# A change to a kernel

A Trainium2 kernel in raw Bass. Each change is traced through the code before it is run; then its result is given, and at the end why.

## The inputs

From the reference program:

~~~python
D_MODEL = 1024
BATCH = 1
SEQ = 512
DEPTH = 2
N_EVEN = (DEPTH + 1) // 2
N_ODD = DEPTH // 2
NORM_EPS = 1e-6
D_FF = 4 * D_MODEL
LRU_WIDTH = D_MODEL // 2
LRU_BLOCKS = 8
LRU_BLOCK = LRU_WIDTH // LRU_BLOCKS
CONV_WIDTH = 4
LRU_C = 8.0
RWKV_WIDTH = D_MODEL // 2
RWKV_HEAD = 64
RWKV_HEADS = RWKV_WIDTH // RWKV_HEAD
DECAY_LORA = 64
AAA_LORA = 64
GATE_LORA = 128
RWKV_LN_EPS = 64e-5
RWKV_COLS = 3 * RWKV_WIDTH + DECAY_LORA + AAA_LORA + GATE_LORA
AB_IN = 2 * LRU_WIDTH + RWKV_COLS
RET_HEADS = 4
RET_QK = D_MODEL
RET_V = 2 * D_MODEL
RET_DK = RET_QK // RET_HEADS
RET_DV = RET_V // RET_HEADS
RET_CHUNK = 128
RET_EPS = 1e-6
ROPE_BASE = 10000.0
RET_IN = 2 * RET_QK + 2 * RET_V
kernel_name = "hybrid_rglru_rwkv7_retention_trunk"
~~~

The reference program's inputs, by name, type and shape:

~~~text
x: float32 [1, 512, 1024]
norm_mix_pre: float32 [2, 1024]
norm_mix_post: float32 [2, 1024]
norm_ffn_pre: float32 [2, 1024]
norm_ffn_post: float32 [2, 1024]
ffn_w_in: float32 [2, 1024, 4096]
ffn_w_out: float32 [2, 4096, 1024]
ab_w_in: float32 [1, 1024, 2816]
ab_w_out: float32 [1, 1024, 1024]
lru_conv_w: float32 [1, 4, 512]
lru_conv_b: float32 [1, 512]
lru_wa: float32 [1, 8, 64, 64]
lru_ba: float32 [1, 512]
lru_wx: float32 [1, 8, 64, 64]
lru_bx: float32 [1, 512]
lru_lambda: float32 [1, 512]
rwkv_mu: float32 [1, 1792]
rwkv_w0: float32 [1, 512]
rwkv_w2: float32 [1, 64, 512]
rwkv_a0: float32 [1, 512]
rwkv_a2: float32 [1, 64, 512]
rwkv_g2: float32 [1, 128, 512]
rwkv_k_k: float32 [1, 512]
rwkv_k_a: float32 [1, 512]
rwkv_r_k: float32 [1, 512]
rwkv_ln_w: float32 [1, 512]
rwkv_ln_b: float32 [1, 512]
ret_w_in: float32 [1, 1024, 6144]
ret_w_out: float32 [1, 2048, 1024]
~~~

## The kernel

This version passes the check below. Parts that the changes do not touch are left out, as marked.

~~~python
from contextlib import ExitStack
import numpy as np
import concourse.bass as bass
from concourse import mybir
F32 = mybir.dt.float32
F32R = mybir.dt.float32r
ALU = mybir.AluOpType
ACT = mybir.ActivationFunctionType
P = 128
D = 1024
T = 512
KT = D // P
TT = T // P
FF = 4 * D
EPS = 1e-6
C = 64
# ... lines 17 to 20 left out
EXP_HALF = float(np.exp(-0.5))
RET_HEADS = 4
RET_DV = 512
CHUNK = 2048
RING = 3
QUARTERS = 4
# ... lines 27 to 30 left out
AG_CHUNKS = [in_chunk(pair) + 2 for pair in range(PAIRS)]
FFN0_CHUNK = 17
RET_CHUNK0 = FFN0_CHUNK + 8 * QUARTERS
# ... lines 34 to 40 stand in the diff
V_MIX = V_LAM + PAIRS
V_ONE = V_MIX + 3 * PAIRS
NVEC = V_ONE + 1
# ... lines 44 to 52 left out
R_COS, R_SIN, R_DECAY = 0, T, 2 * T
NRET = 2 * T + RET_HEADS * T
# ... lines 55 to 74 left out
SERIES_OF = {name: (group, k, len(names.split())) for group, names in SERIES.items()
# ... lines 76 to 84 left out
    for at, r, k in ((K_D16T, col, row), (K_D16, row, col)):
# ... lines 86 to 101 left out
class Count:
    def __init__(self):
        self.n = [0] * 8
    def next(self, b):
        self.n[b] += 1
        return self.n[b]
    def now(self, b):
        return self.n[b]
def trunk_kernel(nc, x, weights, pairs, vectors, const, ret_const, last_gain, out):
    with ExitStack() as ctx:
        def sb(name, cols, dt=F32):
            return ctx.enter_context(nc.sbuf_tensor(name, [P] + (cols if isinstance(cols, list) else [cols]), dt))
        sems = {}
        def S(name):
            name = SERIES_OF.get(name, (name,))[0]
            if name not in sems:
                sems[name] = ctx.enter_context(nc.semaphore(name))
            return sems[name]
        def nth(name, n):
            if name not in SERIES_OF:
                return S(name), n
            _, place, size = SERIES_OF[name]
# ... lines 124 to 127 left out
        fT = nc.alloc_sbuf_tensor_at("fT", [P, TT, D], F32, offset=f_at)
# ... lines 129 to 132 left out
        raw, WL, WH = [], [], []
        for i in range(RING):
            at = ring + i * 8 * CHUNK
# ... lines 136 to 142 left out
        pre_root, pre_rstd, post_root, post_rstd = (small[:, i, :] for i in range(4))
# ... lines 144 to 149 left out
        class Place:
            def __init__(self, at=start):
                self.at = at
            def __call__(self, name, cols, dt=F32):
                cols = cols if isinstance(cols, list) else [cols]
                t = nc.alloc_sbuf_tensor_at(name, [P] + cols, dt, offset=self.at)
                self.at += (int(np.prod(cols)) * 4 + 31) // 32 * 32
                assert self.at <= start + ARENA, (name, self.at - start)
# ... lines 158 to 161 left out
        NORM = norm.at
# ... lines 163 to 174 left out
        BDa, BDx = ab("BDa", P), ab("BDx", P)
        kkm, kkroot, kkinv, lnroot, lninv, PC = (ab(n, 8) for n in
                                                 ("kkm", "kkroot", "kkinv", "lnroot", "lninv", "PC"))
# ... lines 178 to 184 stand in the diff
        re = Place(NORM)
        qkH, qkL, qk, BH, BL, yv = ([] for _ in range(6))
        for i in range(2):
            at = re.at
            over = Place(at)
            qH, kH = over(f"qH{i}", [2, T], F32R), over(f"kH{i}", [2, T], F32R)
            qL, kL = over(f"qL{i}", [2, T], F32R), over(f"kL{i}", [2, T], F32R)
            over = Place(at + 16 * T)
# ... lines 193 to 197 left out
            yv.append(nc.alloc_sbuf_tensor_at(f"yv{i}", [P, 4, T], F32, offset=re.at))
            BL.append(re(f"BL{i}", [4, T], F32R))
        VH = re("VH", [TT, T], F32R)
        VL = nc.alloc_sbuf_tensor_at("VL", [P, TT, T], F32R, offset=start + 16 * T)
        SC_AT, NSC = [0, 512, 896, 1152], 1280
        SH = re("SH", NSC, F32R)
        Sc = nc.alloc_sbuf_tensor_at("Sc", [P, NSC], F32, offset=re.at)
        SL = re("SL", NSC, F32R)
        rc = re("rc", NRET)
        ysq = hn
        twin = [ctx.enter_context(nc.psum_tensor(f"bank{2 * i}", [P, 2 * T], F32)) for i in range(4)]
        bank = [twin[i // 2][:, i % 2 * T:(i % 2 + 1) * T] for i in range(8)]
# ... lines 210 to 216 left out
        A = [(AH[:, kt, :], AL[:, kt, :]) for kt in range(KT)]
# ... lines 218 to 222 left out
        def gain(layer, kind, kt):
            i = V_NORM + (layer * 4 + kind) * KT + kt
            return vec[:, i:i + 1]
        def pv(q, pair):
# ... lines 227 to 232 stand in the diff
        def second_half_hi(act, c):
            act.wait_ge(S(f"raw_loaded{c}"), 16)
            nc.scalar.activation(WH[c][:, CHUNK // 2:], raw[c][:, CHUNK // 2:], ACT.Copy).then_inc(S("w_hi"), 1)
        def first_half_lo(dve, c):
            dve.wait_ge(S("half_hi"), c + 1)
            nc.vector.tensor_tensor(WL[c][:, :CHUNK // 2], raw[c][:, :CHUNK // 2], WH[c][:, :CHUNK // 2],
                                    ALU.subtract).then_inc(S("half_lo"), 1)
        def second_half_lo(dve, c):
            dve.wait_ge(S("w_hi"), c + 1)
            nc.vector.tensor_tensor(WL[c][:, CHUNK // 2:], raw[c][:, CHUNK // 2:], WH[c][:, CHUNK // 2:],
                                    ALU.subtract).then_inc(S("w_lo"), 1)
        def split_hi(act, c):
            if c < ALL_CHUNKS:
                i, n = c % RING, size(c)
                act.wait_ge(S(f"raw_loaded{i}"), c // RING * 16 + 16)
                nc.scalar.activation(WH[i][:, :n], raw[i][:, :n], ACT.Copy).then_inc(S("w_hi"), 1)
        def split_lo(dve, c):
            if c < ALL_CHUNKS:
                i, n = c % RING, size(c)
                dve.wait_ge(S("w_hi"), c + 1)
                nc.vector.tensor_tensor(WL[i][:, :n], raw[i][:, :n], WH[i][:, :n], ALU.subtract).then_inc(S("w_lo"), 1)
        def chunk_ready(pe, c):
            pe.wait_ge(S("w_lo"), c + 1)
# ... lines 256 to 260 left out
        def units(pe, use, banks, ws, xs, left=0, tile_ready=None, part=None):
            for b in banks if part is None or part[0] == 0 else ():
                n = use.next(b)
                if n > 1:
                    pe.wait_ge(S(f"acc_free{b}"), n - 1)
            for k, (xh, xl) in enumerate(xs):
# ... lines 267 to 270 left out
                for b, w in zip(banks, ws):
                    wh, wl = w[k]
                    first = k == (part[0] if part else 0) and b == banks[0]
                    mm = pe.matmul(bank[b][:], wh, xh, start=(k == 0), stop=False)
                    if first and left > 0:
                        mm.then_inc(S("chunk_left"), 1)
                    mm = pe.matmul(bank[b][:], wh, xl, start=False, stop=False)
                    if first and left > 1:
                        mm.then_inc(S("chunk_left"), 1)
                    mm = pe.matmul(bank[b][:], wl, xh, start=False, stop=(k == len(xs) - 1))
                    if k == len(xs) - 1:
                        mm.then_inc(S(f"acc_full{b}"), 1)
# ... lines 283 to 347 left out
        def x_low(dve, m, layer, kind, kt):
            dve.wait_ge(S("x_hi"), m * KT + kt + 1)
            nc.vector.scalar_tensor_tensor(XL[:, kt, :], h[:, kt, :], gain(layer, kind, kt), XH[:, kt, :],
                                           ALU.mult, ALU.subtract).then_inc(S("x_lo"), 1)
        def pre_sums_dve(dve, m):
            for i in range(3):
# ... lines 354 to 356 left out
                nc.vector.tensor_tensor(sum_a, sum_a if i else sq[:, 0, :], sq[:, 2 * i + 2, :],
                                        ALU.add).then_inc(S("hsq_sum_a"), 1)
        def pre_sums_pool(pool, m):
            for i in range(3):
# ... lines 361 to 363 left out
                nc.gpsimd.tensor_tensor(sum_b, sum_b if i else sq[:, 1, :], sq[:, 2 * i + 3, :],
                                        ALU.add).then_inc(S("hsq_sum_b"), 1)
# ... lines 366 to 368 left out
        def post_sum_pool(pool, m):
            for i in range(3):
# ... lines 371 to 373 left out
                nc.gpsimd.tensor_tensor(sum_a, sum_a if i else sq[:, 0, :], sq[:, 2 * i + 2, :],
                                        ALU.add).then_inc(S("fsq_sum_a"), 1)
        def post_sum_dve(dve, m, i):
# ... lines 377 to 379 left out
            nc.vector.tensor_tensor(sum_b, sum_b if i else sq[:, 1, :], sq[:, 2 * i + 3, :],
                                    ALU.add).then_inc(S("fsq_sum_b"), 1)
        def add_to_h(ops, kt):
            ops.tensor_tensor(h[:, kt, :], h[:, kt, :], hn[:, kt % 2, :],
                              ALU.add).then_inc(S("h_odd" if kt % 2 else "h_even"), 1)
        def residual_dve(dve, m, post, pre=None):
            dve.wait_ge(S("post_root"), m + 1)
            nc.vector.reciprocal(post_rstd, post_root).then_inc(S("post_rstd"), 1)
# ... lines 388 to 403 left out
        def add_to_f(dve, use, b, m, first):
            n = use.next(b)
            dve.wait_ge(S(f"acc_full{b}"), n)
            if first:
                nc.vector.tensor_copy(f[:, m, :], bank[b][:]).then_inc(S(f"acc_free{b}"), 1)
            else:
                nc.vector.tensor_tensor(f[:, m, :], f[:, m, :], bank[b][:], ALU.add).then_inc(S(f"acc_free{b}"), 1)
# ... lines 411 to 413 left out
                mm = pe.transpose(bank[4 + 2 * (t % 2) + kt // 4][:, kt % 4 * P:(kt % 4 + 1) * P],
                                  h[:, kt, t * P:(t + 1) * P], eye)
            mm.then_inc(S("h_turned"), 1)
# ... lines 417 to 424 stand in the diff
                    u = use.next(b)
                    if u > 1:
                        pe.wait_ge(S(f"acc_free{b}"), u - 1)
                for half in range(2):
                    cj = c + 4 + 2 * n + half
                    chunk_ready(pe, cj)
                    for t, b in enumerate(banks):
                        tok = slice(t * P, (t + 1) * P)
                        for k in range(4):
                            kt = 4 * half + k
                            if n == 0 and t == 0:
                                pe.wait_ge(S("a_lo"), done + kt + 1)
                            wh, wl = (w[cj % RING][:, k * T:(k + 1) * T] for w in (WH, WL))
                            mm = pe.matmul(bank[b][:], AH[:, kt, tok], wh, start=(kt == 0), stop=False)
                            if t == 0 and k == 0:
                                mm.then_inc(S("chunk_left"), 1)
                            pe.matmul(bank[b][:], AH[:, kt, tok], wl, start=False, stop=False)
                            mm = pe.matmul(bank[b][:], AL[:, kt, tok], wh, start=False, stop=(kt == KT - 1))
                        if half == 1:
                            mm.then_inc(S(f"acc_full{b}"), 1)
        def out_by_token_act(act, use, c, q):
            for n, banks in enumerate(TOKEN_BANKS):
                split_hi(act, c + 6 + 2 * n)
                for t, b in enumerate(banks):
                    u = use.next(b)
                    if q == QUARTERS - 1:
                        act.wait_ge(S(f"acc_free{b}"), u)
                        if n * TT + t >= 2:
                            act.wait_ge(S("token_squares"), n * TT + t - 1)
                        nc.scalar.activation(hn[:, t % 2, :], fT[:, t, n * T:(n + 1) * T], ACT.Square,
                                             accum_out=squares[:, n, t:t + 1]).then_inc(S("token_squares"), 1)
                        if n:
                            act.wait_ge(S("token_sum"), t + 1)
                            nc.scalar.activation(post_root[:, t:t + 1], squares[:, 2, t:t + 1], ACT.Sqrt,
                                                 bias=epsc[:, 0:1], scale=1.0 / D).then_inc(S("token_root"), 1)
                    if t == 1:
                        split_hi(act, c + 7 + 2 * n)
        def out_by_token_dve(dve, use, c, q):
            def part(x, t, n):
                return x[:, t, n * T:(n + 1) * T]
            def stored(t):
# ... lines 466 to 473 stand in the diff
                    u = use.next(b)
                    dve.wait_ge(S(f"acc_full{b}"), u)
                    if q == 0:
                        nc.vector.tensor_copy(part(fT, t, n), bank[b][:]).then_inc(S(f"acc_free{b}"), 1)
                    else:
                        nc.vector.tensor_tensor(part(fT, t, n), part(fT, t, n), bank[b][:],
                                                ALU.add).then_inc(S(f"acc_free{b}"), 1)
                    if q == QUARTERS - 1:
                        dve.wait_ge(S("gain_loaded"), 16)
                        dve.wait_ge(S(f"acc_free{b}"), u)
                        nc.vector.tensor_tensor(part(uT, t, n), part(fT, t, n), gain_row[:, n * T:(n + 1) * T],
                                                ALU.mult).then_inc(S("token_term"), 1)
                        if n:
                            dve.wait_ge(S("token_squares"), TT + t + 1)
                            nc.vector.tensor_tensor(squares[:, 2, t:t + 1], squares[:, 0, t:t + 1], squares[:, 1, t:t + 1],
                                                    ALU.add).then_inc(S("token_sum"), 1)
                            if t == 0:
                                dve.wait_ge(S("h_by_token"), 2 * TT)
                            else:
                                stored(t - 1)
                            dve.wait_ge(S("token_root"), t + 1)
                            nc.vector.reciprocal(post_rstd[:, t:t + 1],
                                                 post_root[:, t:t + 1]).then_inc(S("token_rstd"), 1)
                    if t == 1:
# ... lines 498 to 507 stand in the diff
                    cj = c + j // 2
                    if q == 0 and j == 0:
                        chunk_ready(pe, cj + 1)
# ... lines 511 to 520 left out
                    chunk_ready(pe, cj)
                    for k in range(2):
# ... lines 523 to 525 left out
                        if layer and q == 1 and j < 4:
                            t = j + k
                            if t >= 2:
                                pe.wait_ge(S("h_by_token"), 2 * t - 2)
                            else:
                                for b in (4 + 2 * t, 5 + 2 * t):
                                    pe.wait_ge(S(f"acc_free{b}"), use.now(b))
                            turn_h_pe(pe, t)
# ... lines 534 to 566 stand in the diff
                        u = use.next(b)
                        dve.wait_ge(S(f"acc_full{b}"), u)
                        if j >= 2:
                            dve.wait_ge(S("a_lo"), done + j - 1)
# ... lines 571 to 590 stand in the diff
            if pair == 0 and name in ("k", "r"):
                return 2 if name == "k" else 7
            return 1 if name in ("r", "v") else 0
        def in_unit(pe, use, name, pair, part=(0, KT)):
# ... lines 595 to 597 left out
            if new and part[0] == 0 and c != 1:
                chunk_ready(pe, c)
            units(pe, use, [in_bank(name, pair)], [columns(c, half, KT, P if name == "ag" else 2 * P)], X,
                  1 if new and part[0] == 0 and (name != "k" or pair == 0) else 0, part=part)
        def in_evac(dve, use, name, pair):
            b = in_bank(name, pair)
            n = use.next(b)
            dve.wait_ge(S(f"acc_full{b}"), n)
# ... lines 606 to 609 left out
            nc.vector.tensor_tensor(dst, bank[b][:], rB[:], ALU.mult).then_inc(S(f"acc_free{b}"), 1)
            dve.wait_ge(S(f"acc_free{b}"), n)
        CH = [(i, par, j) for i in range(NCH // 2) for par in range(2) for j in range(2)]
        def square(half, i):
            at = half * (T // 2) + i * C
            return slice(at, at + C)
        def vectors_to_t(pe, pr, lhsT, rhs, signal, left=0):
            for n, (i, par, j) in enumerate(CH):
                rows, cols = ROWS[j], slice((2 * i + par) * C, (2 * i + par + 1) * C)
                mm = pe.matmul(bank[2 * pr + j][ROWS[par], i * C:(i + 1) * C], lhsT[rows, cols], rhs[rows, cols],
                               start=True, stop=True)
                if left and n == 0:
                    mm.then_inc(S("chunk_left"), 1)
# ... lines 623 to 625 left out
        def two_vectors_to_t(pe, pr, lhsT, rhs, signal):
            for i, par, j in CH:
                rows, cols = ROWS[j], slice((2 * i + par) * C, (2 * i + par + 1) * C)
                mm = pe.matmul(two_sums(pr, j, par, i), lhsT[rows, cols], rhs[rows, :, cols], start=True, stop=True)
            mm.then_inc(S(signal), 1)
        def two_turned(pe, pr, lhsT, rhs, signal):
            for i, par, j in CH:
                rows, cols = ROWS[j], square(par, i)
# ... lines 634 to 643 left out
        def vectors_to_n(pe, b, lhsT, rhs, signal):
            for i, par, j in CH:
                rows, cols = ROWS[j], slice((2 * i + par) * C, (2 * i + par + 1) * C)
                mm = pe.matmul(bank[b][rows, square(par, i)], lhsT[rows, cols], rhs[rows, cols], start=True, stop=True)
            mm.then_inc(S(signal), 1)
        def turned(pe, pr, lhsT, rhs, signal):
            for i, par, j in CH:
                rows, cols = ROWS[j], square(par, i)
# ... lines 652 to 654 left out
        def kept(pe, b, lhsT, rhs, signal):
            for i, par, j in CH:
                rows, cols = ROWS[j], square(par, i)
# ... lines 658 to 683 left out
        LAST = PAIRS - 1
# ... lines 685 to 690 left out
        def out_units(pe, use, pair, ms=range(KT)):
# ... lines 692 to 771 left out
        def chunks_pe(pe, use, p):
# ... lines 773 to 836 left out
            def over_tokens(c):
                i, par = c // 2, c % 2
                rows = ROWS[par]
                for j in range(2):
                    cols = square(j, i)
                    if c < NCH - 1:
                        to = bank[1 + par][ROWS[j], i * C:(i + 1) * C]
# ... lines 844 to 847 left out
                for j in range(2):
                    cols = square(j, i)
                    to = bank[6 + par][ROWS[j], i * C:(i + 1) * C]
# ... lines 851 to 984 left out
        def front_dve(dve, use, p):
# ... lines 986 to 1017 left out
            if p == PAIRS:
                last = [out_bank(m, LAST - 1) for m in range(KT)]
# ... lines 1020 to 1118 left out
        def chunks_dve(dve, use, p):
# ... lines 1120 to 1131 left out
            def add(m):
                if p in FILLED:
                    add_to_f(dve, use, out_bank(m, p - 1), m, p == 1)
# ... lines 1135 to 1218 left out
        def ret_pe(pe, use, m):
            for hd in range(RET_HEADS):
# ... lines 1221 to 1224 left out
                cols = [columns(c, 0), columns(c, 1), columns(c + 1, 0), columns(c + 1, 1)]
# ... lines 1226 to 1244 left out
                for half in range(2):
                    cv = c + 2 + half
                    chunk_ready(pe, cv)
                    for k in range(4):
                        kt = half * 4 + k
                        wh, wl = (w[cv % RING][:, k * T:(k + 1) * T] for w in (WH, WL))
# ... lines 1251 to 1278 left out
                for E in range(4):
                    dv = slice(E * P, (E + 1) * P)
                    for J in range(TT):
                        to, at = bank[2 + E][:, J * P:], slice(SC_AT[J], SC_AT[J] + T - J * P)
# ... lines 1283 to 1286 left out
                        mm = pe.matmul(to, VL[:, J, dv], SH[:, at], start=False, stop=(J == TT - 1),
                                       skip_group_check=True)
# ... lines 1289 to 1301 left out
                banks = ret_out_banks(hd)
# ... lines 1303 to 1325 left out
        def ret_act(act, use, m):
            for hd in range(RET_HEADS):
# ... lines 1328 to 1350 left out
                for J in range(TT):
                    at = slice(SC_AT[J], SC_AT[J] + T - J * P)
# ... lines 1353 to 1383 left out
        def ret_dve(dve, use, m):
# ... lines 1385 to 1390 left out
            for hd in range(RET_HEADS):
# ... lines 1392 to 1401 left out
                for i, dst in enumerate(qk[here]):
# ... lines 1403 to 1416 left out
                    nc.vector.tensor_tensor(dst[:, 1, :], rt[:, 2, :], rt[:, 3, :], ALU.add).then_inc(S("qk_rotated"), 1)
# ... lines 1418 to 1423 left out
                for t in range(TT):
                    dve.wait_ge(S("v_hi"), n4 + t + 1)
                    nc.vector.scalar_tensor_tensor(VL[:, t, :], bank[2 + t][:], pre_rstd[:, t:t + 1], VH[:, t, :],
                                                   ALU.mult, ALU.subtract).then_inc(S("v_lo"), 1)
                def gate_out(E):
                    n = use.next(E % 2)
                    dve.wait_ge(S(f"acc_full{E % 2}"), n)
                    nc.vector.tensor_tensor(sg[:, E, :], bank[E % 2][:], rB[:],
                                            ALU.mult).then_inc(S(f"acc_free{E % 2}"), 1)
                gate_out(0)
                for J in range(TT):
                    dve.wait_ge(S("scores"), n4 + J + 1)
                    at = R_DECAY + T * hd
                    nc.vector.tensor_tensor(Sc[:, SC_AT[J]:SC_AT[J] + T - J * P], bank[2 + J][:, 0:T - J * P],
                                            rc[:, at:at + T - J * P], ALU.mult).then_inc(S("decayed"), 1)
                for J in range(TT):
                    at = slice(SC_AT[J], SC_AT[J] + T - J * P)
                    dve.wait_ge(S("s_hi"), n4 + J + 1)
                    nc.vector.tensor_tensor(SL[:, at], Sc[:, at], SH[:, at], ALU.subtract).then_inc(S("s_lo"), 1)
# ... lines 1443 to 1454 left out
                nc.vector.reciprocal(post_rstd, post_root).then_inc(S("y_inv"), 1)
# ... lines 1456 to 1459 left out
                for E in range(5):
# ... lines 1461 to 1464 left out
                    if E:
                        dve.wait_ge(S("y_hi"), n4 + E)
                        nc.vector.tensor_tensor(BL[here][:, E - 1, :], yv[here][:, E - 1, :], BH[here][:, E - 1, :],
                                                ALU.subtract).then_inc(S("y_lo"), 1)
                if hd == 0:
                    continue
                split_lo(dve, c + 8)
                banks = ret_out_banks(hd)
                for j in range(KT):
                    add_to_f(dve, use, banks[j], j, hd == 1)
                    if hd < RET_LAST:
                        if j == 5:
                            split_lo(dve, c + 9)
                        continue
                    if j in (1, 3):
                        split_lo(dve, c + 9 + j // 2)
                    if j in (4, 6):
# ... lines 1482 to 1489 stand in the diff
            for j in range(4):
                sync.dma_start(h[:, 2 * j:2 * j + 2, :], x[j * 2 * P:(j + 1) * 2 * P, :].rearrange("(k p) t -> p k t", p=P)
                               ).then_inc(S(f"x_loaded{j}"), 16)
                if j == 0:
                    sync.dma_start(raw[0][:, :H], weights[0][:, :H]).then_inc(S("half_loaded0"), 16)
                if j == 1:
                    sync.dma_start(raw[0][:, H:], weights[0][:, H:]).then_inc(S("raw_loaded0"), 16)
            sync.dma_start(raw[1][:, :H], weights[1][:, :H]).then_inc(S("half_loaded1"), 16)
            sync.dma_start(raw[1][:, H:], weights[1][:, H:]).then_inc(S("raw_loaded1"), 16)
            sync.dma_start(cst[:], const).then_inc(S("const_loaded"), 16)
# ... lines 1500 to 1513 stand in the diff
            nc.gpsimd.memset(epsc[:, 1:2], LN_EPS).then_inc(S("eps"), 1)
            for U, w in ((Ur, 1), (Uk, 1), (Uv, 1), (Uax, 3)):
                nc.gpsimd.memset(U[:, 0:w], 0.0).then_inc(S("edge_zero"), 1)
            nc.gpsimd.memset(BDa[:], 0.0).then_inc(S("blocks_zero"), 1)
            nc.gpsimd.memset(BDx[:], 0.0).then_inc(S("blocks_zero"), 1)
            for p in range(2):
                pool.dma_start(pp[p][:], pairs[p]).then_inc(S(f"pp_loaded{p}"), 16)
            for p in range(PAIRS):
# ... lines 1522 to 1535 stand in the diff
                        nc.gpsimd.tensor_tensor(sum_a, ysq[:, 0, :], ysq[:, 1, :], ALU.add).then_inc(S("ysq_summed"), 1)
# ... lines 1537 to 1543 stand in the diff
            for _ in range(7):
                pe.matmul(bank[7][:], rB[:, 0:P], rB[:], start=True, stop=True)
            pe.wait_ge(S("vec_loaded"), 16)
            pe.wait_ge(S("ones_ready"), 1)
# ... lines 1548 to 1550 left out
            chunk_ready(pe, 0)
# ... lines 1552 to 1554 left out
            pre_spread_pe(pe, 0)
            mixers_ab(pe, use, front_pe, chunks_pe)
            last_out_pe(pe, use)
# ... lines 1558 to 1564 stand in the diff
            act.wait_ge(S("vec_loaded"), 16)
            act.wait_ge(S("sp_abs"), 1)
            nc.scalar.activation(sp[:, 2, :], sp[:, 1, :], ACT.Exp, scale=-1.0).then_inc(S("sp_exp"), 1)
# ... lines 1568 to 1578 left out
            split_hi(act, 2)
# ... lines 1580 to 1588 left out
            for m, run, c0, layer, kind in ((1, ffn_act, FFN0_CHUNK, 0, 2), (2, ret_act, RET_CHUNK0, 1, 0),
                                            (3, ffn_act, FFN1_CHUNK, 1, 2)):
                pre_tiles_act(act, m, layer, kind)
                split_hi(act, c0 + 2)
                pre_root_act(act, m)
                pre_copy_act(act, m)
                if m == 2:
# ... lines 1596 to 1602 stand in the diff
            dve.wait_ge(S("vec_loaded"), 16)
            V.memset(ones1, 1.0).then_inc(S("ones_ready"), 1)
            lam = vec[:, V_LAM:V_LAM + PAIRS]
# ... lines 1606 to 1608 left out
            def step(ins):
                ins.then_inc(S("sp_step"), 1)
                steps[0] += 1
                dve.wait_ge(S("sp_step"), steps[0])
            def power_step(k):
                step(V.scalar_tensor_tensor(sp[:, 7, :], sp[:, 7, :], 1.0 / k, sp[:, 6, :], ALU.add, ALU.mult))
            dve.wait_ge(S("sp_exp"), 1)
            step(V.tensor_scalar(sp[:, 3, :], sp[:, 2, :], 2.0, None, ALU.add))
# ... lines 1617 to 1626 left out
            step(V.scalar_tensor_tensor(sp[:, 8, :], sp[:, 7, :], 1.0, sp[:, 5, :], ALU.add, ALU.mult))
# ... lines 1628 to 1637 left out
            for i in range(3):
                for k, (total, name) in enumerate(((sum_a, "hsq_sum_a"), (sum_b, "hsq_sum_b"))):
# ... lines 1640 to 1642 left out
                    V.tensor_tensor(total, total if i else sq[:, k, :], sq[:, 2 * i + k + 2, :],
                                    ALU.add).then_inc(S(name), 1)
            dve.wait_ge(S("hsq_sum_a"), 3)
            dve.wait_ge(S("hsq_sum_b"), 3)
            V.tensor_tensor(sum_a, sum_a, sum_b, ALU.add).then_inc(S("hsq_first"), 1)
# ... lines 1648 to 1652 left out
            for j, (U, dst) in enumerate(((Ur, lora), (Uk, gate_in))):
                n = use.next(j)
                dve.wait_ge(S(f"acc_full{j}"), n)
                V.tensor_tensor(U[:, 1:], bank[j][:], rB[:], ALU.mult).then_inc(S(f"acc_free{j}"), 1)
                dve.wait_ge(S(f"acc_free{j}"), n)
                if j:
                    dve.wait_ge(S("lora_mixed"), 1)
                V.tensor_tensor(mixdiff[:], U[:, 0:T], U[:, 1:T + 1], ALU.subtract).then_inc(S("lora_diff"), 1)
                dve.wait_ge(S("lora_diff"), j + 1)
                V.scalar_tensor_tensor(dst[:], mixdiff[:], vec[:, V_MU_LORA + j:V_MU_LORA + j + 1], U[:, 1:T + 1],
                                       ALU.mult, ALU.add).then_inc(S("lora_mixed"), 1)
# ... lines 1664 to 1678 left out
def tile_rows(w, rows, cols):
    part = w[rows, cols]
# ... lines 1681 to 1749 left out
def kernel(**inputs):
# ... lines 1751 to 1753 left out
    const, ret_const = constants()
# ... lines 1755 to 1769 left out
~~~

## The check

Each version is built for the chip and then run in the instruction-level simulator with its race detector on. The run must end, and the outputs must be finite and agree with the reference within bounds. A version can fail by a data race, a semaphore race, a deadlock, NaN or inf, wrong values, a read of memory that it has not written, or a refusal by the build. The simulator fills memory that was never written with NaN and refuses most reads of bytes that still belong to an earlier tile.

## Change 1, to the kernel above

~~~diff
--- before.py
+++ after.py
@@ -34,7 +34,11 @@
 RET_AT = [RET_CHUNK0 + c for c in (0, 6, 14, 22)]
 RET_LAST = RET_HEADS - 1
 FFN1_CHUNK = RET_CHUNK0 + 8 * RET_HEADS
-ALL_CHUNKS = FFN1_CHUNK + 8 * QUARTERS
+SEVEN = 3
+FFN1_AT = [FFN1_CHUNK + 11 * q for q in range(SEVEN + 1)]
+ALL_CHUNKS = FFN1_AT[SEVEN] + 8
+HALF = T // 2
+PIECES = CHUNK // T
 V_NORM = 0
 V_MU_LORA = 2 * 4 * KT
 V_LAM = V_MU_LORA + 2
@@ -178,7 +182,13 @@
         ffn = Place(NORM)
         AH, AL = ffn("AH", [KT, T], F32R), ffn("AL", [KT, T], F32R)
         relu, squared = ffn("relu", [2, T]), ffn("squared", [2, T])
-        hT, gain_row = ffn("hT", [TT, D]), ffn("gain_row", D)
+        S_low, gain_row = ffn("S_low", [4, 4, HALF], F32R), ffn("gain_row", D)
+        hT = [h[:, :, t * P:(t + 1) * P] for t in range(TT)]
+        S_high = nc.alloc_sbuf_tensor_at("S_high", [P, 4, 4, HALF], F32R, offset=start)
+        first_squared = nc.alloc_sbuf_tensor_at("first_squared", [P, 4, T], F32, offset=start + 4 * KT * T)
+        S_both = nc.alloc_sbuf_tensor_at("S_both", [P, 4, HALF], F32, offset=ffn.at - 4 * D)
+        blocks_at = ffn.at - 4 * D - 16 * 2 * T
+        block = [nc.alloc_sbuf_tensor_at(f"block{i}", [P, 4, T], F32, offset=blocks_at + i * 16 * T) for i in range(2)]
         uT = nc.alloc_sbuf_tensor_at("uT", [P, TT, D], F32, offset=start)
         gates = Place()
         sg, rt = gates("sg", [4, T]), gates("rt", [4, T])
@@ -227,6 +237,19 @@
             return pp[pair % 2][:, q:q + 1]
         def size(c):
             return CHUNK // 2 if c in AG_CHUNKS else CHUNK
+        sums_of_blocks = nc.dram_tensor("sums_of_blocks", (SEVEN, 4, P, CHUNK), F32).ap()
+        FACTORS = ((0, False), (1, False), (1, True), (0, True), (3, True), (3, False), (2, True))
+        def chunk_source(c):
+            if c < FFN1_CHUNK:
+                return weights[c][:, :size(c)]
+            q = min((c - FFN1_CHUNK) // 11, SEVEN)
+            i = c - FFN1_AT[q]
+            if q < SEVEN and i >= 4:
+                k, is_sum = FACTORS[i - 4]
+                if is_sum:
+                    return sums_of_blocks[q, k]
+                i = 4 + k
+            return weights[FFN1_CHUNK + 8 * q + i]
         def first_half_hi(act, c):
             act.wait_ge(S(f"half_loaded{c}"), 16)
             nc.scalar.activation(WH[c][:, :CHUNK // 2], raw[c][:, :CHUNK // 2], ACT.Copy).then_inc(S("half_hi"), 1)
@@ -417,8 +440,8 @@
         def turn_h_act(act, t):
             act.wait_ge(S("h_turned"), t + 1)
             for n in range(2):
-                nc.scalar.activation(hT[:, t, n * T:(n + 1) * T], bank[4 + 2 * (t % 2) + n][:],
-                                     ACT.Copy).then_inc(S("h_by_token"), 1)
+                to = hT[t][:, 4 * n:4 * n + 4, :]
+                nc.scalar.activation(to, bank[4 + 2 * (t % 2) + n].rearrange("p (k c) -> p k c", c=P), ACT.Copy).then_inc(S("h_by_token"), 1)
         def out_by_token_pe(pe, use, c, done):
             for n, banks in enumerate(TOKEN_BANKS):
                 for b in banks:
@@ -466,8 +489,8 @@
                 dve.wait_ge(S("token_rstd"), t + 1)
                 for n in range(2):
                     dve.wait_ge(S("token_term"), n * TT + t + 1)
-                    nc.vector.scalar_tensor_tensor(part(hT, t, n), part(uT, t, n), post_rstd[:, t:t + 1], part(hT, t, n),
-                                                   ALU.mult, ALU.add).then_inc(S("out_ready"), 1)
+                    u, at = part(uT, t, n).rearrange("p (k c) -> p k c", c=P), hT[t][:, 4 * n:4 * n + 4, :]
+                    nc.vector.scalar_tensor_tensor(at, u, post_rstd[:, t:t + 1], at, ALU.mult, ALU.add).then_inc(S("out_ready"), 1)
             for n, banks in enumerate(TOKEN_BANKS):
                 split_lo(dve, c + 6 + 2 * n)
                 for t, b in enumerate(banks):
@@ -498,10 +521,112 @@
                         split_lo(dve, c + 7 + 2 * n)
             if q == QUARTERS - 1:
                 stored(TT - 1)
+        def blocks_of(q, t):
+            early, late = slice(t * P, (t + 1) * P), slice(HALF + t * P, HALF + (t + 1) * P)
+            def summed(i):
+                return [(S_high[:, i, k, early], S_low[:, i, k, early]) for k in range(4)]
+            return ([(AH[:, k, early], AL[:, k, early]) for k in range(4)],
+                    [(AH[:, 4 + k, early], AL[:, 4 + k, early]) for k in range(4)],
+                    [(AH[:, 4 + k, late], AL[:, 4 + k, late]) for k in range(4)],
+                    summed(0), summed(1), summed(3), summed(2))
+        SEVEN_BANKS = ((4, 5), (6, 7), (0, 1), (2, 3), (4, 5), (2, 3), (4, 5))
+        ADDED = (False, False, False, False, True, True, True)
+        def seven_pe(pe, use, c, q, done):
+            for i, banks in enumerate(SEVEN_BANKS):
+                ci = c + 4 + i
+                chunk_ready(pe, ci)
+                for t, b in enumerate(banks):
+                    u = use.next(b)
+                    if u > 1:
+                        pe.wait_ge(S(f"acc_free{b}"), u - 1)
+                    for k, (xh, xl) in enumerate(blocks_of(q, t)[i]):
+                        if t == 0 and i < 2:
+                            pe.wait_ge(S("a_lo"), done + 4 * i + k + 1)
+                        if t == 0 and i == 3:
+                            pe.wait_ge(S("sums_lo"), 4 * q + k + 1)
+                        wh, wl = (w[ci % RING][:, k * T:(k + 1) * T] for w in (WH, WL))
+                        mm = pe.matmul(bank[b][:], xh, wh, start=(k == 0 and not ADDED[i]), stop=False, skip_group_check=True)
+                        if t == 0 and k == 0:
+                            mm.then_inc(S("chunk_left"), 1)
+                        pe.matmul(bank[b][:], xh, wl, start=False, stop=False, skip_group_check=True)
+                        mm = pe.matmul(bank[b][:], xl, wh, start=False, stop=(k == 3), skip_group_check=True)
+                    mm.then_inc(S(f"acc_full{b}"), 1)
+        def seven_act(act, use, c, q):
+            sums_high(act, q, 3)
+            for i, banks in enumerate(SEVEN_BANKS):
+                split_hi(act, c + 6 + i)
+                for b in banks:
+                    use.next(b)
+        def sums_high(act, q, k):
+            act.wait_ge(S("s_step"), 16 * q + 4 * k + 4)
+            nc.scalar.activation(S_high[:, :, k, :], S_both[:], ACT.Copy).then_inc(S("sums_hi"), 1)
+        def sums_low(dve, q, k):
+            dve.wait_ge(S("sums_hi"), 4 * q + k + 1)
+            nc.vector.tensor_tensor(S_low[:, :, k, :], S_both[:], S_high[:, :, k, :], ALU.subtract).then_inc(S("sums_lo"), 1)
+        ADDENDS = (((0, 0, 1),), ((0, 0, 1),), ((1, 0, -1),), ((1, 1, 1),), ((0, 1, 1),), ((0, 1, 1),), ((1, 0, 1), (1, 1, 1)))
+        def seven_dve(dve, use, c, q):
+            sums_low(dve, q, 3)
+            begun = set()
+            for i, banks in enumerate(SEVEN_BANKS):
+                split_lo(dve, c + 6 + i)
+                for t, b in enumerate(banks):
+                    u = use.next(b)
+                    dve.wait_ge(S(f"acc_full{b}"), u)
+                    for tokens, outputs, sign in ADDENDS[i]:
+                        to = fT[:, 2 * tokens + t, outputs * T:(outputs + 1) * T]
+                        if q == 0 and (tokens, outputs, t) not in begun:
+                            begun.add((tokens, outputs, t))
+                            ins = nc.vector.tensor_scalar(to, bank[b][:], float(sign), None, ALU.mult)
+                        else:
+                            ins = nc.vector.tensor_tensor(to, to, bank[b][:], ALU.add if sign > 0 else ALU.subtract)
+                    ins.then_inc(S(f"acc_free{b}"), 1)
+        def activation_sums(pool):
+            for q in range(SEVEN):
+                for k in range(4):
+                    n = 4 * q + k
+                    pool.wait_ge(S("a_square"), 8 * QUARTERS + 8 * q + 4 + k + 1)
+                    if n:
+                        pool.wait_ge(S("sums_lo"), n)
+                    a11, a21 = first_squared[:, k, 0:HALF], first_squared[:, k, HALF:T]
+                    a12, a22 = squared[:, k % 2, 0:HALF], squared[:, k % 2, HALF:T]
+                    nc.gpsimd.tensor_tensor(S_both[:, 0, :], a21, a22, ALU.add).then_inc(S("s_step"), 1)
+                    nc.gpsimd.tensor_tensor(S_both[:, 2, :], a11, a21, ALU.subtract).then_inc(S("s_step"), 1)
+                    pool.wait_ge(S("s_step"), 4 * n + 1)
+                    nc.gpsimd.tensor_tensor(S_both[:, 1, :], S_both[:, 0, :], a11, ALU.subtract).then_inc(S("s_step"), 1)
+                    pool.wait_ge(S("s_step"), 4 * n + 3)
+                    nc.gpsimd.tensor_tensor(S_both[:, 3, :], a12, S_both[:, 1, :], ALU.subtract).then_inc(S("s_step"), 1)
+        def weight_sums(pool):
+            pieces = [(q, slice(j * T, (j + 1) * T)) for q in range(SEVEN) for j in range(PIECES)]
+            def load(n):
+                q, cols = pieces[n]
+                if n >= 2:
+                    pool.wait_ge(S("sums_stored"), 16 * (n - 1))
+                at = FFN1_CHUNK + 8 * q + 4
+                pool.dma_start(block[n % 2][:], weights[at:at + 4, :, cols].rearrange("k p c -> p k c")
+                               ).then_inc(S(f"block_loaded{n % 2}"), 16)
+            load(0)
+            for n, (q, cols) in enumerate(pieces):
+                if n + 1 < len(pieces):
+                    load(n + 1)
+                pool.wait_ge(S(f"block_loaded{n % 2}"), n // 2 * 16 + 16)
+                b11, b21, b12, b22 = (block[n % 2][:, i, :] for i in range(4))
+                nc.gpsimd.tensor_tensor(b11, b12, b11, ALU.subtract).then_inc(S("sum_step"), 1)
+                pool.wait_ge(S("sum_step"), 4 * n + 1)
+                nc.gpsimd.tensor_tensor(b12, b22, b12, ALU.subtract).then_inc(S("sum_step"), 1)
+                pool.wait_ge(S("sum_step"), 4 * n + 2)
+                nc.gpsimd.tensor_tensor(b22, b22, b11, ALU.subtract).then_inc(S("sum_step"), 1)
+                pool.wait_ge(S("sum_step"), 4 * n + 3)
+                nc.gpsimd.tensor_tensor(b21, b22, b21, ALU.subtract).then_inc(S("sum_step"), 1)
+                pool.wait_ge(S("sum_step"), 4 * n + 4)
+                pool.dma_start(sums_of_blocks[q, :, :, cols].rearrange("k p c -> p k c"), block[n % 2][:]
+                               ).then_inc(S("sums_stored"), 16)
+            pool.wait_ge(S("sums_stored"), 16 * len(pieces))
+        def quarter_at(c0, layer, q):
+            return FFN1_AT[q] if layer else c0 + 8 * q
         def ffn_pe(pe, use, c0, m, layer):
             for q in range(QUARTERS):
                 done = 8 * QUARTERS * layer + 8 * q
-                c = c0 + 8 * q
+                c = quarter_at(c0, layer, q)
                 def a_tile(kt):
                     pe.wait_ge(S("a_lo"), done + kt + 1)
                 for j in range(0, 8 if layer else 16, 2):
@@ -534,33 +659,42 @@
                 if layer:
                     if q == 1:
                         pe.wait_ge(S("h_by_token"), 2 * TT)
-                    out_by_token_pe(pe, use, c, done)
+                    if q < SEVEN:
+                        seven_pe(pe, use, c, q, done)
+                    else:
+                        out_by_token_pe(pe, use, c, done)
             if not layer:
                 post_norm_pe(pe, m)
         def ffn_act(act, use, c0, m, layer):
             for q in range(QUARTERS):
-                done = 8 * QUARTERS * layer + 8 * q
+                c = quarter_at(c0, layer, q)
                 for j in range(8 if layer else 16):
                     b = j % 4
                     if j < 8:
                         act.wait_ge(S(f"acc_free{b}"), use.next(b))
-                        nc.scalar.activation(AH[:, j, :], relu[:, j % 2, :], ACT.Square).then_inc(S("a_hi"), 1)
+                        n = HALF if layer and q < SEVEN and j < 4 else T
+                        nc.scalar.activation(AH[:, j, :n], relu[:, j % 2, :n], ACT.Square).then_inc(S("a_hi"), 1)
                     elif q == QUARTERS - 1:
                         square_f(act, m, j - 8, use, b)
                     else:
                         use.next(b)
                     if j % 2 == 0 and (q or j):
-                        split_hi(act, c0 + 8 * q + j // 2 + 2)
+                        split_hi(act, c + j // 2 + 2)
                     if layer and q == 1 and j < 4:
                         turn_h_act(act, j)
-                if layer:
-                    out_by_token_act(act, use, c0 + 8 * q, q)
+                    if layer and q < SEVEN and j > 4:
+                        sums_high(act, q, j - 5)
+                if layer and q < SEVEN:
+                    seven_act(act, use, c, q)
+                elif layer:
+                    out_by_token_act(act, use, c, q)
             if not layer:
                 post_root_act(act, m)
         def ffn_dve(dve, use, c0, m, layer):
             dve.wait_ge(S("rb_ready"), m + 1)
             for q in range(QUARTERS):
                 done = 8 * QUARTERS * layer + 8 * q
+                c = quarter_at(c0, layer, q)
                 for j in range(8 if layer else 16):
                     b = j % 4
                     if j < 8:
@@ -571,20 +705,27 @@
                         nc.vector.scalar_tensor_tensor(relu[:, j % 2, :], bank[b][:], 0.0, rB[:], ALU.max,
                                                        ALU.mult).then_inc(S(f"acc_free{b}"), 1)
                         dve.wait_ge(S(f"acc_free{b}"), u)
-                        nc.vector.tensor_tensor(squared[:, j % 2, :], relu[:, j % 2, :], relu[:, j % 2, :],
-                                                ALU.mult).then_inc(S("a_square"), 1)
+                        n, square = T, squared[:, j % 2, :]
+                        if layer and q < SEVEN and j < 4:
+                            n, square = HALF, first_squared[:, j, :]
+                        if layer and q + j // 6:
+                            dve.wait_ge(S("s_step"), 16 * min(q, SEVEN) + (4 * (j - 5) if j >= 6 and q < SEVEN else 0))
+                        nc.vector.tensor_tensor(square, relu[:, j % 2, :], relu[:, j % 2, :], ALU.mult).then_inc(S("a_square"), 1)
                         dve.wait_ge(S("a_square"), done + j + 1)
                         dve.wait_ge(S("a_hi"), done + j + 1)
-                        nc.vector.tensor_tensor(AL[:, j, :], squared[:, j % 2, :], AH[:, j, :],
-                                                ALU.subtract).then_inc(S("a_lo"), 1)
+                        nc.vector.tensor_tensor(AL[:, j, :n], square[:, :n], AH[:, j, :n], ALU.subtract).then_inc(S("a_lo"), 1)
                     else:
                         add_to_f(dve, use, b, j - 8, q == 0)
                         if q == QUARTERS - 1 and j in (12, 14):
                             post_sum_dve(dve, m, j // 2 - 6)
                     if j % 2 == 0 and (q or j):
-                        split_lo(dve, c0 + 8 * q + j // 2 + 2)
-                if layer:
-                    out_by_token_dve(dve, use, c0 + 8 * q, q)
+                        split_lo(dve, c + j // 2 + 2)
+                    if layer and q < SEVEN and j > 4:
+                        sums_low(dve, q, j - 5)
+                if layer and q < SEVEN:
+                    seven_dve(dve, use, c, q)
+                elif layer:
+                    out_by_token_dve(dve, use, c, q)
         UNITS = {"k": (0, 1), "r": (0, 0), "v": (1, 0), "ax": (1, 1), "ag": (2, 0)}
         ROWS = (slice(0, C), slice(C, P))
         def in_bank(name, pair):
@@ -1482,8 +1623,8 @@
                         post_sum_dve(dve, m, j // 2 - 2)
                 if hd == RET_LAST:
                     split_lo(dve, c + 11)
-        block = ctx.enter_context(nc.Block())
-        @block.sync
+        program = ctx.enter_context(nc.Block())
+        @program.sync
         def _(sync):
             sync.dma_start(vec[:], vectors).then_inc(S("vec_loaded"), 16)
             H = CHUNK // 2
@@ -1500,14 +1641,16 @@
             for c in range(2, ALL_CHUNKS):
                 if c >= RING:
                     sync.wait_ge(S("chunk_left"), c - RING + 2)
-                sync.dma_start(raw[c % RING][:, :size(c)], weights[c][:, :size(c)]).then_inc(S(f"raw_loaded{c % RING}"), 16)
+                if c == FFN1_CHUNK:
+                    sync.wait_ge(S("sums_stored"), 16 * SEVEN * PIECES)
+                sync.dma_start(raw[c % RING][:, :size(c)], chunk_source(c)).then_inc(S(f"raw_loaded{c % RING}"), 16)
             for t in range(TT):
                 for n in range(2):
                     sync.wait_ge(S("out_ready"), 2 * t + n + 1)
-                    sync.dma_start(out[t * P:(t + 1) * P, n * T:(n + 1) * T],
-                                   hT[:, t, n * T:(n + 1) * T]).then_inc(S("out_stored"), 16)
+                    to = out[t * P:(t + 1) * P, n * T:(n + 1) * T].rearrange("p (k c) -> p k c", c=P)
+                    sync.dma_start(to, hT[t][:, 4 * n:4 * n + 4, :]).then_inc(S("out_stored"), 16)
             sync.wait_ge(S("out_stored"), 2 * TT * 16)
-        @block.gpsimd
+        @program.gpsimd
         def _(pool):
             nc.gpsimd.memset(rB[:], 0.0).then_inc(S("zeros_ready"), 1)
             nc.gpsimd.memset(epsc[:, 0:1], EPS).then_inc(S("eps"), 1)
@@ -1522,14 +1665,16 @@
                 front_pool(pool, p)
                 chunks_pool(pool, p)
             for m in range(3):
+                if m == 1:
+                    weight_sums(pool)
+                    pool.dma_start(rc[:], ret_const).then_inc(S("rc_loaded"), 16)
                 post_sum_pool(pool, m)
                 residual_pool(pool, m)
                 pre_sums_pool(pool, m + 1)
                 if m == 2:
-                    pool.wait_ge(S("decayed"), 4 * RET_HEADS)
+                    activation_sums(pool)
+                    pool.wait_ge(S("sums_lo"), 4 * SEVEN)
                     pool.dma_start(gain_row[:], last_gain).then_inc(S("gain_loaded"), 16)
-                if m == 0:
-                    pool.dma_start(rc[:], ret_const).then_inc(S("rc_loaded"), 16)
                 if m == 1:
                     for hd in range(RET_HEADS):
                         pool.wait_ge(S("ysq_ready"), 4 * hd + 2)
@@ -1537,7 +1682,7 @@
                         pool.wait_ge(S("ysq_ready"), 4 * hd + 3)
                         pool.wait_ge(S("ysq_summed"), 2 * hd + 1)
                         nc.gpsimd.tensor_tensor(sum_a, sum_a, ysq[:, 0, :], ALU.add).then_inc(S("ysq_summed"), 1)
-        @block.tensor
+        @program.tensor
         def _(pe):
             use = Count()
             pe.wait_ge(S("zeros_ready"), 1)
@@ -1558,7 +1703,7 @@
             ffn_pe(pe, use, FFN0_CHUNK, 1, 0)
             ret_pe(pe, use, 2)
             ffn_pe(pe, use, FFN1_CHUNK, 3, 1)
-        @block.scalar
+        @program.scalar
         def _(act):
             use = Count()
             act.wait_ge(S("eps"), 2)
@@ -1596,7 +1741,7 @@
                     ret_act(act, use, m)
                 else:
                     ffn_act(act, use, c0, m, layer)
-        @block.vector
+        @program.vector
         def _(dve):
             use = Count()
             V = nc.vector
~~~

### Trace

1. Hunks in order.
 - Constants: SEVEN=3, FFN1_AT steps by 11, ALL_CHUNKS = FFN1_AT[3]+8, HALF=256, PIECES=4.
 - Buffers: S_low replaces hT, and hT becomes views of h. S_high sits at start and first_squared at start+16384. S_both lies over gain_row, and block0/1 lie over S_low.
 - DRAM tensor sums_of_blocks, FACTORS and chunk_source.
 - turn_h_act and stored use the h views.
 - New blocks_of, seven_pe/act/dve, sums_high/low, activation_sums and weight_sums. They use banks 0 to 7 and semaphores s_step, sums_hi, sums_lo, sum_step, sums_stored, block_loaded0/1.
 - ffn_pe/act/dve branch on q < SEVEN.
 - `block` is renamed `program`. The sync loads use chunk_source. Pool order changes for rc and gain_row.

2. Sizes. S_low is 4·4·256·4 = 16384 bytes, the same as the old hT. S_both is 4096 bytes, the size of gain_row. Each block is 8192 bytes, so the two fill S_low exactly. S_high ends at start+16384, where first_squared begins. What norm places between start and NORM is left out, so the remaining aliases cannot be read in full.

3. h as hT: is h overwritten too early? The transpose of block t reads h[:, kt, tP:(t+1)P] for all eight kt. turn_h_act waits `h_turned` t+1 and then writes that same block. Token blocks are disjoint. The output DMA reads what `out_ready` covers. Closed.

4. Weight sums, n=0,1,11. load(1) precedes piece 0. load(2), in trip 1, waits sums_stored 16, which is store 0 on block 0. load(11), in trip 10, waits 160, which is ten stores. The end waits 192. Waits on block_loaded{n%2} are 16, 16, 32, ..., 96. Every in-place subtract waits sum_step for the previous one. Sync waits 16·3·4 = 192 before FFN1_CHUNK. The blocks are drained before post_sum_pool(1), so before retention can reuse that space. rc is loaded after the drain. Closed.

5. Arithmetic. The blocks load as b11, b21, b12, b22. Stored values are T1=B12-B11 (0), T4=T2-B21 (1), T3=B22-B12 (2) and T2=B22-T1 (3). Activations give S1=A21+A22, S2=S1-A11, S3=A11-A21, S4=A12-S2. Products in order are A11B11, A12B21, A22T4, S1T1, S2T2, S4B22, S3T3. Banks 4/5 accumulate P1, P1+S2T2, then +S3T3. Banks 2/3 accumulate S1T1, then +S4B22. ADDENDS gives C11=P1+P2, C21=U3-A22T4, C22=S1T1+U3, C12=U2+S1T1+S4B22. All four are right. No start=True falls in banks 4/5 or 2/3 between the members of a group, so the has_written bits stay set as the Trainium skill's PSUM page describes.

6. Chunks. For q=0 the splits reach c+3, c+4, c+5 in the j loop, then c+6..c+12 in the product loop. The next quarter starts at c+11 and its j=0 splits c+13. For q=3, c+8 and c+9 exceed ALL_CHUNKS and are skipped. seven_pe increments chunk_left once per chunk. Product 4 needs acc_free4 from product 0, which DVE gives before its split for product 4. No cycle.

7. Activation sums. k=0 at q=0 waits a_square 37, which is j=4. DVE at j=6 waits s_step 4 and at j=7 waits 8. At q=1, j=0 it waits 16, and at q=3 it waits 48. So squared and first_squared are not overwritten early. For n>0, Pool waits sums_lo n before rewriting S_both. sums_low waits sums_hi, so both readers are done. At q=0, j=5: Pool needs a_square for j=4, ACT needs s_step 4, DVE needs sums_hi 1; it terminates. S_high for q+1 is written only after a unit of q+1, behind the PE's last read for q. gain_row waits sums_lo 12. Closed.

8. fT on DVE: is the partial sum ordered between products? At q=0, i=0, t=0, DVE waits acc_full4 and runs `tensor_scalar(to, bank[b][:], ...)` into fT[:,0,0:512], incrementing acc_free4. Then come i=0, t=1 on bank 5, and split_lo(c+7). At i=1, t=0, DVE waits acc_full6 and runs `tensor_tensor(to, to, bank[b][:], ...)`, which reads fT[:,0,0:512] again.

9. Which wait covers the first write? Direct: none, as seven_dve never waits acc_free. Through acc_full6: the PE's product 1 waits only acc_free6 from bank 6's previous use, chunk_ready(c+5) and a_lo; none follows the new fT write. Through split_lo(c+7): w_hi follows raw_loaded, which follows chunk_left on product 1's first matmul, again not acc_free4. seven_act only calls use.next. So no path leads from the completion of the i=0 write to the i=1 read.

10. Does DVE queue order supply it? The Trainium skill's Vector page says the DRAIN does not make a same-engine read-after-write safe and that a semaphore is wanted. It also reports that one intervening DVE op removed the stale read on silicon, so values would probably be right here. The race detector concerns ordering rather than timing. The surrounding code waits even with ops between: out_by_token_dve waits `acc_free{b}` before rereading fT, stored waits token_term, and activation_sums waits s_step 4n+1 although another op was issued in between.

11. Other pairs. i=4 writes C12 from bank 4 and i=5 rereads it from bank 2, where the PE waited only for product 3's acc_free2. The same gap appears. i=6 rereads C21 and C22 from i=2 and i=3; the PE waited acc_free4 of product 4, later on the DVE queue, so those are covered. Across quarters, bank 4's first product waits acc_free4 of i=6, which covers C11.

12. Operands. Pool touches only SBUF. Each DVE op has at most one PSUM input. The rearranged bank view is 4 by 128 within one bank. Seven semaphore names are added; the total is not visible. Host packing against the larger ALL_CHUNKS is left out.

13. Weighing. The product algebra, chunk counts and buffer handovers hold. The open place is fT between products 0 and 1, repeated between 4 and 5: a same-engine read-after-write with no wait on any schedule. The forecast is that the race detector reports it; a pass would require it to accept DVE queue order there.

Verdict before the run: it fails with a data race (chance of passing: 37 in 100).

### Result

The version failed with a data race.

~~~text
RaceCondition: Single-core race (core 0)
READ(fT_49) without proper synchronization with prior op WRITE(fT_49) which is DVE instruction #890, but this READ is only synchronized with DVE instructions through #887.
Prior Instruction I-12438 : DVE TensorScalarPtr wait:S[acc_full4]>=9 out=[dt.float32@fT_49_set:[[4096, 128], [1, 512]]] in=[dt.float32@bank4_set:[[1024, 128], [1, 512]], 1] op0=AluOpType.mult reverse0=False op1=AluOpType.bypass reverse1=False apply_transpose=False is_tensor_scalar_addr=False is_scalar_tensor_tensor=False is_tensor_tensor_scan=False negate_second_output=False  update:S[acc_free4]++1
Current Instruction I-12444 : DVE TensorTensor wait:S[acc_full6]>=7 out=[dt.float32@fT_49_set:[[4096, 128], [1, 512]]] in=[dt.float32@fT_49_set:[[4096, 128], [1, 512]], dt.float32@bank6_set:[[1024, 128], [1, 512]]] op=AluOpType.add  update:S[acc_free6]++1
~~~

## Trying a fix

Steps 8 and 9 found this: WRITE #890 is product 0's tensor_scalar from bank4, and the READ is product 1's add from bank6, covered only through #887. Waiting acc_free{b} after every product also closes step 11's bank 4 to bank 2 pair.

~~~diff
--- before.py
+++ after.py
@@ -581,4 +581,5 @@
                             ins = nc.vector.tensor_tensor(to, to, bank[b][:], ALU.add if sign > 0 else ALU.subtract)
                     ins.then_inc(S(f"acc_free{b}"), 1)
+                    dve.wait_ge(S(f"acc_free{b}"), u)
         def activation_sums(pool):
             for q in range(SEVEN):
~~~

Each fT write now completes before the DVE queue goes on, including both updates of product 6, whose last one carries the increment. The DVE waits for its own already issued increment, with u equal to the use count, so no cycle or new semaphore arises. The remaining risk is a fault the run had not reached: aliases of S_high and first_squared over left-out buffers, or the accuracy of the seven-product sums. The traced handovers make a pass likely. Chance of passing: 85 in 100.

The patched version passed the check.

The run confirms that waiting `acc_free{b}` up to `u` closes the fT race and that no fault it hid stops the check; the patched version was not run on a chip. It adds more order than needed: only products 1 and 5 lacked a path, yet the DVE now waits after every bank of all seven products. That gives up issuing the next DVE operation before the previous fT update completes. No further place needs mending.

## Why change 1 failed

The rule, from the message, is that a DVE read of bytes which an earlier DVE instruction wrote needs a path from that write's completion; the engine's queue alone gives none. Before the change each fT slice took one bank per quarter, always the same one, so the PE's `acc_free{b}` wait before refilling it supplied the path. The Trainium skill's Vector page measured that one intervening DVE op removes the stale read. Here the bank 5 write and a weight split lie between, so stale values on a chip are unlikely (not run).

The trace in hindsight. The forecast was right. Steps 8 and 9 decided it, and the message confirms them. Recounted, step 6 has false words: "c+8 and c+9 exceed ALL_CHUNKS"; at q=3, c+8 equals it, and both are still skipped by `c < ALL_CHUNKS`. Step 10 counts the `acc_free{b}` wait of `out_by_token_dve` among waits with ops between; there the reread of fT follows its write with no DVE op between, so that wait is no such example. The gap between products 4 and 5 in step 11 stands in the code, and the patched version closes it with the same wait. The doubt whether DVE queue order satisfies the detector is settled: it does not. Step 2 rested partly on left-out lines, as did step 12 on host packing and the semaphore total.

To carry over. When one accumulation into an SBUF slice is split over several PSUM banks, follow the slice: each read-modify-write on DVE needs a path from the completion of the previous write of that slice, and the bank's own `acc_full` wait may not give one.
